# A change to a kernel

A Trainium2 kernel in Tile. Each change is traced through the code before it is run; then its result is given, and at the end why.

## The inputs

From the reference program:

~~~python
D_MODEL = 2048
BATCH = 1
SEQ = 256
DEPTH = 2
HEAD_DIM = 64
N_Q_HEADS = 16
N_KV_HEADS = 4
Q_PER_KV = N_Q_HEADS // N_KV_HEADS
ATTN_WIDTH = N_Q_HEADS * HEAD_DIM
KV_WIDTH = N_KV_HEADS * HEAD_DIM
WINDOW = 128
BLOCK = 128
ROPE_THETA = 10000.0
SGU_GROUPS = 8
SGU_GROUP_DIM = 128
SGU_WIDTH = SGU_GROUPS * SGU_GROUP_DIM
CHUNK = 128
N_BRANCHES = 2
D_FF = ((-(-8 * D_MODEL // 3) + 255) // 256) * 256
IN_WIDTH = ATTN_WIDTH + 2 * KV_WIDTH + 2 * SGU_WIDTH + N_BRANCHES * D_MODEL
EPS = 1e-6
kernel_name = "hybrid_gated_swa_sgu_block"
_drawn_inputs = setup_inputs
def setup_inputs(seed: int = 0) -> dict:
    key = jax.random.key(seed)
    ks = jax.random.split(key, 17)
    D = D_MODEL
    def nrm(k, shape, scale):
        return jax.random.normal(k, shape, jnp.float32) * scale
    return {
        "x": nrm(ks[0], (BATCH, SEQ, D), 1.0),
        "mix_norm": 1.0 + nrm(ks[1], (DEPTH, D), 0.02),
        "w_in": nrm(ks[2], (DEPTH, D, IN_WIDTH), D ** -0.5),
        "q_norm": 1.0 + nrm(ks[3], (DEPTH, HEAD_DIM), 0.02),
        "k_norm": 1.0 + nrm(ks[4], (DEPTH, HEAD_DIM), 0.02),
        "sinks": nrm(ks[5], (DEPTH, N_Q_HEADS), 0.5),
        "sgu_ln_g": 1.0 + nrm(ks[6], (DEPTH, SGU_WIDTH), 0.02),
        "sgu_ln_b": nrm(ks[7], (DEPTH, SGU_WIDTH), 0.02),
        "w_spatial": nrm(ks[8], (DEPTH, SGU_GROUPS, CHUNK, CHUNK), 0.5 * CHUNK ** -0.5),
        "b_spatial": 1.0 + nrm(ks[9], (DEPTH, SGU_GROUPS, CHUNK), 0.02),
        "w_attn_branch": nrm(ks[10], (DEPTH, ATTN_WIDTH, D), ATTN_WIDTH ** -0.5),
        "w_sgu_branch": nrm(ks[11], (DEPTH, SGU_WIDTH, D), SGU_WIDTH ** -0.5),
        "w_out": nrm(ks[12], (DEPTH, D, D), D ** -0.5),
        "ffn_norm": 1.0 + nrm(ks[13], (DEPTH, D), 0.02),
        "w_gate": nrm(ks[14], (DEPTH, D, D_FF), D ** -0.5),
        "w_up": nrm(ks[15], (DEPTH, D, D_FF), D ** -0.5),
        "w_down": nrm(ks[16], (DEPTH, D_FF, D), D_FF ** -0.5),
    }
def setup_inputs(seed=0):
    import zlib
    import numpy as np
    out = dict(_drawn_inputs(seed))
    spreads = {}
    factors = {'mix_norm': 4.044,
     'q_norm': 8.0,
     'k_norm': 8.0,
     'sinks': 197.044,
     'sgu_ln_g': 24.456,
     'sgu_ln_b': 24.146,
     'b_spatial': 5.525,
     'ffn_norm': 10.292}
    for name, (base, spread) in spreads.items():
        noise = np.random.default_rng([zlib.crc32(name.encode()), seed]).standard_normal(out[name].shape)
        drawn = base * np.exp(spread * noise) if base else spread * noise
        out[name] = __import__('jax').numpy.asarray(drawn.astype(out[name].dtype))
    for name, factor in factors.items():
        out[name] = (out[name] * factor).astype(out[name].dtype)
    return out
~~~

## The kernel

This version passes the check below. Parts that the changes do not touch are left out, as marked.

~~~python
from contextlib import ExitStack
import concourse.bass as bass
import concourse.tile as tile
from concourse import mybir
from concourse.masks import make_identity
from concourse._compat import with_exitstack
F32 = mybir.dt.float32
F32R = mybir.dt.float32r
AF = mybir.ActivationFunctionType
ALU = mybir.AluOpType
AX = mybir.AxisListType
P = 128
NT = 2
S = P * NT
D = 2048
DEPTH = 2
HD = 64
NQ = 16
NKV = 4
QW = NQ * HD
KVW = NKV * HD
G = 8
SW = G * P
FF = 5632
CW = 512
NCH = D // CW
EPS = 1e-6
B = 32
W_LOAD = 7
ROUNDS = ((0, 4), (4, 8), (8, 11))
WINO = 0
WINO_NORM = 5, 6, 8, 9, 10, 11
WINO_IN = 6, 7, 8, 12, 13, 14
WINO_FIRST = 6, 7, 8, 9, 10, 11
WINO_MIX = 6, 7, 9, 10, 11, 13
WINO_HID = 11, 12, 17, 18, 19, 20
WINO_END = 9, 10, 12, 13, 14, 15
W_SPLIT = 4
X_FETCH = 2
HID_TWO = (1, 2, 2), (0, 0, 0), (1, 0, 0), (0, 0, 2), (1, 0, 2), (1, 1, 2),
W_HID = 15
FFN_TWO = (1, 0), (1, 1), (1, 2), (2, 0), (2, 1), (2, 2), (1, 3), (0, 2)
W_TWO = 17
W_SUM = 6
W_FIRST, N_FIRST = 3, 10
N_WARM = 8
K_TURN = 7
Q_TURN = 7
W_TURN = 9
SCORES = (17, 22, 27, 32), (37, 42, 47, 52)
V_GELU, V_STEP = 4, 6
U_GELU, U_MIX, U_TURN = 7, (3, 9), (32, 39)
VALUES = (34, 44), (54, 64)
LOAD_BY = (2, 4, 5, 5)
FIRST_PART = [[(("kv", 0),), (("q", 0),)] + early + [(("v", 0),), (("v", 1),), (("gate", 1), ("u", 0)), (("u", 1), ("gate", 2)),
                                                  (("gate", 3), ("gate", 4))]
              for early in ([(("q", 1),), (("gate", 0),)], [(("q", 1), ("gate", 0))])]
@with_exitstack
def hybrid_trunk(ctx: ExitStack, tc: tile.TileContext, x, mix_norm, w_in, q_norm, k_norm, sinks,
                 sgu_ln_g, sgu_ln_b, w_spatial, b_spatial, w_attn_branch, w_sgu_branch, w_out,
                 ffn_norm, w_gate, w_up, w_down, cosine, sine, out):
    nc = tc.nc
    const = ctx.enter_context(tc.tile_pool(name="const", bufs=1))
    lay = ctx.enter_context(tc.tile_pool(name="lay", bufs=1))
    big = ctx.enter_context(tc.tile_pool(name="big", bufs=31))
    wraw = ctx.enter_context(tc.tile_pool(name="wraw", bufs=5))
    wsp = ctx.enter_context(tc.tile_pool(name="wsp", bufs=4))
    tmp = ctx.enter_context(tc.tile_pool(name="tmp", bufs=4))
    small = ctx.enter_context(tc.tile_pool(name="small", bufs=4))
    ps_acc = ctx.enter_context(tc.tile_pool(name="ps_acc", bufs=4, space=bass.MemoryType.PSUM))
    ps_tr = ctx.enter_context(tc.tile_pool(name="ps_tr", bufs=2, space=bass.MemoryType.PSUM))
    ps_at = ctx.enter_context(tc.tile_pool(name="ps_at", bufs=2, space=bass.MemoryType.PSUM))
    names = [0]
    def nm(s):
        names[0] += 1
        return f"{s}_{names[0]}"
    def slot(shape, dt=F32, name="s"):
        return big.tile(shape, dt, tag="s4", name=nm(name))
    def temp(shape=(P, CW), name="t"):
        return tmp.tile(list(shape), F32, tag="t2", name=nm(name))
    def tiny(n, name, bufs=None):
        return small.tile([P, n], F32, tag=f"{name}{n}", name=nm(name), bufs=bufs)
    def cols_of(w_ap, n):
        return [w_ap[:, j * CW:(j + 1) * CW] for j in range(n)]
    O_KV, O_U, O_V, O_GATE = QW, QW + 2 * KVW, QW + 2 * KVW + SW, QW + 2 * KVW + 2 * SW
    NF = FF // CW
    class Plan:
        def __init__(self, key, head, body):
            self.key, self.head, self.body = key, head, body
            self.left = len(head) + len(body)
            self.paired, self.first = bool(head), False
            self.opened, self.acc, self.calls = set(), {}, None
            for e in head + body:
                e["plan"] = self
            for e in body:
                if e["tag"] == "G":
                    self.last_g = e
    raw_no = [0]
    def load_of(w, h, tag="raw"):
        raw_no[0] += 1
        return raw_no[0], w, h, tag
    def half(w, h, tag):
        ld = load_of(w, h)
        return dict(tag=tag, h=h, loads=[ld], src=ld[0])
    def single(key, w):
        return Plan(key, [], [half(w, h, "X") for h in range(w.shape[0] // (2 * P))])
    def rows_of(raw, w, h):
        if w.shape[0] != QW or not any(w is a for a in by_heads):
            return [(raw, w[2 * h * P:2 * (h + 1) * P, :].rearrange("(k p) n -> p k n", p=P))]
        rows = w.rearrange("(c a k d) n -> c a d k n", c=2, a=2, d=HD)
        k = 2 * (h % 2)
        return [(raw[a * HD:(a + 1) * HD], rows[h // 2, a, :, k:k + 2]) for a in range(2)]
    def pair(key, wa, wb, by_unit=False, last_later=False, two=False):
        head, p3 = [], []
        both = (WINO, WINO + 1) if two else (WINO,)
        for w in both:
            h1, h2 = 2 * w, 2 * w + 1
            l11, l12, l21, l22 = (load_of(m, h, t if w == WINO else "slot")
                                  for m, h, t in ((wa, h1, "k11"), (wb, h1, "k12"), (wa, h2, "k21"), (wb, h2, "k22")))
            k11, k12, k21, k22 = l11[0], l12[0], l21[0], l22[0]
            head.append([dict(tag="P1", loads=[l11, l12], src=k11),
                         dict(tag="P5", loads=[], sums=[(k11, k12, k11)], src=k11),
                         dict(tag="P2", loads=[l21, l22], src=k21),
                         dict(tag="P6", loads=[], sums=[(k11, k22, k11)], src=k11),
                         dict(tag="P7", loads=[], sums=[(k12, k22, k12)], src=k12),
                         dict(tag="P4", loads=[], sums=[(k21, k21, k11)], src=k21)])
            p3.append(dict(tag="P3", loads=[], src=k22))
            for e in head[-1] + p3[-1:]:
                e["unit"], e["done"] = w, w == both[-1]
        head = [e for es in zip(*head) for e in es]
        rest = [h for h in range(wa.shape[0] // (2 * P)) if h // 2 not in both]
        g, u = [half(wa, h, "G") for h in rest], [half(wb, h, "U") for h in rest]
        body = g[:3] + p3 + g[3:] + u
        g[1]["then"] = "open"
        if last_later:
            body = g[:2] + p3 + u[:2] + g[2:] + u[2:]
        if by_unit:
            body = g[:2] + p3 + u[:2]
            g[0]["then"] = g[1].pop("then")
            for i in range(2, len(rest), 2):
                body += g[i:i + 2] + u[i:i + 2]
        return Plan(key, head, body)
    plans, by_heads = [], []
    for l in range(DEPTH):
        wl = w_in[l]
        def of_in(kind, c):
            o = {"kv": O_KV, "q": 0, "v": O_V, "u": O_U, "gate": O_GATE}[kind] + c * CW
            return wl[:, o:o + CW]
        for f in FIRST_PART[l]:
            plans.append((single if len(f) == 1 else pair)(("in", l), *(of_in(*c) for c in f)))
        by_heads += cols_of(w_attn_branch[l], NCH)
        c_ = by_heads[-NCH:]
        plans += [pair(("att", l), c_[0], c_[1])] + [single(("att", l), w) for w in c_[2:]]
        plans[-3].first = True
        c_ = cols_of(w_sgu_branch[l], NCH)
        plans += [pair(("in", l), of_in("gate", 5), of_in("gate", 6)), pair(("sgu", l), c_[0], c_[1]),
                  single(("in", l), of_in("gate", 7)), single(("sgu", l), c_[2]), single(("sgu", l), c_[3])]
        c_ = cols_of(w_out[l], NCH)
        plans += [pair(("mix", l), c_[j], c_[j + 1], last_later=j == 0) for j in range(0, NCH, 2)]
        for r, (f0, f1) in enumerate(ROUNDS):
            for f in range(f0, f1):
                plans.append(pair(("ffn", l), w_gate[l, :, f * CW:(f + 1) * CW], w_up[l, :, f * CW:(f + 1) * CW], f == 0,
                                  two=(r, f - f0) in FFN_TWO))
            c_ = cols_of(w_down[l, f0 * CW:f1 * CW, :], NCH)
            plans += [pair(("hid", l, r), c_[j], c_[j + 1], j == 0, two=(l, r, j) in HID_TWO) for j in range(0, NCH, 2)]
    entries = []
    for p in plans:
        if p.head:
            h, n = p.head, 9 if len(p.head) > 6 else 6 if len(ahead.body) > 5 else 4
            t = [entries.pop() for _ in range(n)][::-1]
            if n == 9:
                order = t[:1] + h[:2] + t[1:3] + h[2:4] + t[3:5] + h[6:8] + h[4:6] + t[5:7] + h[8:10] + t[7:9] + h[10:]
                for i in range(2):
                    h[2 + i]["loads"], h[4 + i]["loads"] = h[4 + i]["loads"], []
            elif n == 6:
                order = [t[0], h[0], t[1], h[1], t[2], t[3], h[3], h[2], t[4], h[4], t[5], h[5]]
            else:
                order = [h[0], t[0], h[1], t[1], h[3], h[2], t[2], h[4], t[3], h[5]]
                if ahead.paired:
                    order = [t[0], h[0], t[1], h[1], t[2], h[3], h[2], h[4], t[3], h[5]]
            if n != 9:
                ahead_of = order[order.index(h[3]) - 1]
                ahead_of["loads"] = ahead_of["loads"] + h[2]["loads"]
                h[2]["loads"] = []
            entries += order
        entries += p.body
        ahead = p
    class Stream:
        def __init__(self):
            self.raws, self.parts = {}, []
            self.asked = self.summed = self.at = 0
        def load(self, upto):
            while self.asked < min(upto, len(entries)):
                for key, w, h, tag in entries[self.asked]["loads"]:
                    raw = (slot([P, 2, CW], name="raw") if tag == "slot" else
                           wraw.tile([P, 2, CW], F32, tag=tag, name=nm("raw"), bufs=None if tag == "raw" else 1))
                    for dst, src in rows_of(raw, w, h):
                        if self.raws:
                            self.loaded = nc.sync.dma_start(dst, src)
                        else:
                            for i in range(2):
                                self.loaded = nc.sync.dma_start(dst[:, i:i + 1], src[:, i:i + 1])
                    self.raws[key] = raw
                self.asked += 1
        def add(self, upto):
            while self.summed < min(upto, len(entries)):
                for d, x, y in entries[self.summed].get("sums", ()):
                    with tc.issue_after(self.last.ins):
                        self.last = nc.vector.tensor_tensor(out=self.raws[d], in0=self.raws[x], in1=self.raws[y],
                                                            op=ALU.subtract)
                self.summed += 1
        def split(self, upto):
            while len(self.parts) < min(upto, len(entries)):
                e = entries[len(self.parts)]
                raw = self.raws[e["src"]]
                hi = wsp.tile([P, 2, CW], F32R, tag="hi", name=nm("whi"))
                lo = wsp.tile([P, 2, CW], F32R, tag="lo", name=nm("wlo"))
                one = len(self.parts) < 2
                for i in ([slice(0, 1), slice(1, 2)] if one else [slice(0, 2)]):
                    if not self.parts and i.start == 0:
                        nc.vector.tensor_copy(hi[:, i, :], raw[:, i, :])
                    else:
                        self.high = nc.scalar.activation(hi[:, i, :], raw[:, i, :], AF.Copy)
                    self.last = nc.vector.tensor_tensor(out=lo[:, i, :], in0=raw[:, i, :], in1=hi[:, i, :].bitcast(F32),
                                            op=ALU.subtract)
                self.parts.append((hi, lo))
        def next(self):
            self.load(self.at + W_LOAD)
            self.split(self.at + (W_FIRST if self.at < N_FIRST else W_SPLIT))
            self.add(self.at + W_SUM)
            self.at += 1
            return self.parts[self.at - 1]
    stream = Stream()
    steps = []
    slot_no = [0]
    def after(n, fn):
        steps.append((slot_no[0] + n, fn))
    def tick():
        slot_no[0] += 1
        due = [s for s in steps if s[0] <= slot_no[0]]
        steps[:] = [s for s in steps if s[0] > slot_no[0]]
        for _, fn in sorted(due, key=lambda s: s[0]):
            with tc.issue_after(stream.last.ins):
                fn()
    def x_rows(dram, c):
        return dram[0, :, c * CW:(c + 1) * CW].rearrange("(t p) n -> p t n", p=P)
    kept_x = ctx.enter_context(tc.tile_pool(name="kept_x", bufs=1, space=bass.MemoryType.DRAM))
    held_x = [kept_x.tile([P, NT, CW], F32, tag=f"x{c}", name=f"held_x{c}") for c in range(NCH)]
    xs = [wraw.tile([P, NT, CW], F32, tag=t, name=nm("x"), bufs=1) for t in ("k11", "k12", "k21", "k22")]
    for c in range(NCH):
        for t in range(NT):
            nc.sync.dma_start(xs[c][:, t, :], x[0, t * P:(t + 1) * P, c * CW:(c + 1) * CW])
        stream.load(LOAD_BY[c])
    first_rows = temp((16, P), "first_rows")
    nc.scalar.dma_start(first_rows, mix_norm[0].rearrange("(k p) -> k p", p=P))
    ident = const.tile([P, P], F32, name="ident")
    make_identity(nc, ident)
    warm = temp((P, P), "warm")
    nc.vector.memset(warm, 0.0)
    table = const.tile([P, 1], F32, name="table")
    nc.scalar.activation(table, warm[:, :1], AF.Copy)
    pw_ = ps_at.tile([P, P], F32, tag="at", name="pwarm")
    for i in range(N_WARM):
        nc.tensor.matmul(pw_, warm, warm, start=True, stop=True)
    pf = ps_at.tile([P, CW], F32, tag="at", name="pf")
    nc.tensor.transpose(pf[:, :16], first_rows, ident[:16, :16])
    first_cols = temp((P, 16), "first_cols")
    nc.vector.tensor_copy(first_cols, pf[:, :16])
    neg_half = const.tile([P, 24], F32, name="neg_half")
    nc.gpsimd.memset(neg_half, -0.5)
    held = const.tile([P, 1], F32, name="held")
    hold = nc.gpsimd.tensor_copy(held, xs[2][:, 1, :1])
    def later(dst, src):
        with tc.issue_after(hold.ins):
            nc.gpsimd.dma_start(dst, src)
    def bcast(dst, row):
        later(dst, row.unsqueeze(0).to_broadcast([P, row.shape[0]]))
    def rsqrt(dst, src, n):
        nc.gpsimd.tensor_tensor(out=dst, in0=src, in1=neg_half[:, :n], op=ALU.pow)
    units_at = {}
    turn_of = [0]
    debt, odd = [0], [False]
    def block(units, h, t):
        k, tt = 2 * (h % 2), slice(t * P, (t + 1) * P)
        return units[h // 2][0][:, k:k + 2, tt], units[h // 2][1][:, k:k + 2, tt]
    def banks(p, which):
        if which not in p.acc:
            other = p.paired and p.key[0] != "in" and which == "a" and not p.first
            if other or p.key[0] == "in":
                odd[0] = other and not odd[0]
            pool, tag = (ps_at, "at") if other and odd[0] else (ps_acc, "acc")
            p.acc[which] = [pool.tile([P, CW], F32, tag=tag, name=nm("acc")) for _ in range(NT)]
        return p.acc[which]
    def add_product(p, ps, u, w, low_first=False):
        (uh, ul), (hi, lo) = u, w
        first = id(ps) not in p.opened
        p.opened.add(id(ps))
        for kk in range(2):
            a, b = uh[:, kk, :], ul[:, kk, :]
            for n, part in enumerate((lo, hi) if low_first else (hi, lo)):
                nc.tensor.matmul(ps, a, part[:, kk, :], start=first and kk + n == 0, stop=False, skip_group_check=True)
            nc.tensor.matmul(ps, b, hi[:, kk, :], start=False, stop=kk == 1, skip_group_check=True)
    def step():
        e = entries[stream.at]
        p, tag = e["plan"], e["tag"]
        units = units_at[p.key]
        w = stream.next()
        if tag in "XGU":
            ps = banks(p, "b" if tag == "U" else "a")
            todo = [(ps[t], block(units, e["h"], t)) for t in range(NT)]
        else:
            which, t, form = {"P1": ("a", 1, (0, 0)), "P2": ("a", 0, (1, 0)), "P6": ("a", 1, 1), "P7": ("a", 1, 2),
                              "P4": ("a", 1, (1, 1)), "P5": ("a", 0, 0), "P3": ("b", 0, 3)}[tag]
            todo = [(banks(p, which)[t], tuple(x[:, form] for x in units[e["unit"]][2:]) if isinstance(form, int)
                     else block(units, 2 * e["unit"] + form[0], form[1]))]
        for ps, u in todo:
            add_product(p, ps, u, w, tag in ("P4", "P7"))
# ... lines 318 to 320 left out
        elif tag == "P5":
            p.kept = slot([P, 2, CW], name="kept")
            nc.scalar.activation(p.kept[:, 1, :], a[0], AF.Copy)
            nc.scalar.activation(a[0], a[1], AF.Copy)
# ... lines 325 to 333 left out
        if p.left == 0 and p.paired:
            p.calls[1](b)
        debt[0] += len(todo)
        if debt[0] >= 2:
            debt[0] -= 2
            if p.left or p.paired:
                tick()
    def run(key):
        p = plans[turn_of[0]]
        turn_of[0] += 1
        assert p.key == key
        return p
    def product(key):
        p = run(key)
        while p.left:
            step()
        return p.acc["a"]
    def product_pair(key, on_a, on_b):
        p = run(key)
        p.calls = (on_a, on_b)
        while p.left:
            step()
    def turn(dst, src, queue):
        box = slot([P, 4, 4, NT, B], name="box")
        iv = src.rearrange("p t (k j c) -> p t k j c", j=4, c=B)
        def blocks(t):
            nc.vector.transpose(box[:, :, :, t, :].rearrange("p j k r -> p k j r"), iv[:, t])
        def gather():
            for j in range(4):
                for i in range(4):
                    q = queue if queue is not None else (nc.sync, nc.gpsimd)[i % 2]
                    q.dma_start(dst[j * B:(j + 1) * B, i], box[i * B:(i + 1) * B, j])
        blocks(0)
        after(1, lambda: (blocks(1), gather()))
    def transposed(units, c, src, cols=None, on_pe=False, wino=None, again=False, queue=nc.gpsimd, late=0):
        uh, ul = units[c] if again else (slot([P, 4, S], F32R, "uh"), slot([P, 4, S], F32R, "ul"))
        def view(ap):
            return ap.rearrange("p k (t i r) -> p (k t) i r", t=NT, r=B)
# ... lines 372 to 385 left out
        if on_pe:
            for b in range(2):
                pt = ps_tr.tile([P, 2, S], F32, tag="tr", name=nm("pt"))
# ... lines 389 to 392 left out
                parts(2 * b, 2, lambda k, step, pt=pt: view(pt[:, k:k + step, :]))
            units[c] = (uh, ul)
            return
        tt = slot([P, 4, 4, NT, B], name="tt")
        turn(tt, src, queue)
        def blocks_of(k0):
            return lambda k, step: tt[:, :, k0 + k:k0 + k + step].rearrange("p i k t r -> p (k t) i r")
        if not wino:
            def done():
                parts(2, 2, blocks_of(2))
                units[c] = (uh, ul)
            after(6 + late, lambda: parts(0, 2, blocks_of(0)))
            after(7 + late, done)
            return
        flat = {}
        def scaled(k0):
            if k0 == 0:
                flat["a"] = slot([P, 4, S], name="flat")
            for k in range(k0, k0 + 2):
                nc.scalar.activation(view(flat["a"][:, k:k + 1, :]), blocks_of(k)(0, 1), AF.Copy,
                                     scale=1.0 if cols is None else cols[:, k:k + 1])
        def split_(h, l, f):
            nc.scalar.activation(h, f, AF.Copy)
            nc.vector.tensor_tensor(out=l, in0=f, in1=h.bitcast(F32), op=ALU.subtract)
        def whole():
            if not again:
                split_(uh, ul, flat["a"])
                units[c] = (uh, ul)
        def sums(n):
            if n == 0:
                flat["s"] = slot([P, 4, 2, P], name="sums")
            ss = flat["s"]
            a11, a12, a21, a22 = (flat["a"][:, 2 * k:2 * k + 2, t * P:(t + 1) * P] for t in range(NT) for k in range(2))
            for o, x0, x1, op in ((0, a21, a22, ALU.add), (1, ss[:, 0], a11, ALU.subtract),
                                  (2, a11, a21, ALU.subtract), (3, a12, ss[:, 1], ALU.subtract))[2 * n:2 * n + 2]:
                nc.vector.tensor_tensor(out=ss[:, o], in0=x0, in1=x1, op=op)
        def finished():
            sh = slot([P, 4, 2, P], F32R, "sh")
            sl = slot([P, 4, 2, P], F32R, "sl")
            split_(sh, sl, flat["s"])
            units[c] = (uh, ul, sh, sl)
        for n, fn in zip(wino, (lambda: scaled(0), lambda: scaled(2), whole,
                                lambda: sums(0), lambda: sums(1), finished)):
            after(n, fn)
    def summed(units, c, at):
        uh, ul = units[c]
        flat = slot([P, 4, S], name="flat")
        nc.vector.tensor_tensor(out=flat, in0=uh.bitcast(F32), in1=ul.bitcast(F32), op=ALU.add)
        ss = slot([P, 4, 2, P], name="sums")
        a11, a12, a21, a22 = (flat[:, 2 * k:2 * k + 2, t * P:(t + 1) * P] for t in range(NT) for k in range(2))
        def sums(n):
            for o, x0, x1, op in ((0, a21, a22, ALU.add), (1, ss[:, 0], a11, ALU.subtract),
                                  (2, a11, a21, ALU.subtract), (3, a12, ss[:, 1], ALU.subtract))[2 * n:2 * n + 2]:
                nc.vector.tensor_tensor(out=ss[:, o], in0=x0, in1=x1, op=op)
        def finished():
            sh = slot([P, 4, 2, P], F32R, "sh")
            sl = slot([P, 4, 2, P], F32R, "sl")
            nc.scalar.activation(sh, ss, AF.Copy)
            nc.vector.tensor_tensor(out=sl, in0=ss, in1=sh.bitcast(F32), op=ALU.subtract)
            units[c] = (uh, ul, sh, sl)
        after(at[0], lambda: sums(0))
        after(at[1], lambda: sums(1))
        after(at[2], finished)
    class Norm:
        def __init__(self, cols, soon=False):
            self.cols, self.soon = cols, soon
            self.ss = [tiny(NCH, f"ss{t}", 2) for t in range(NT)]
            self.units, self.x = [None] * NCH, [None] * NCH
        def squares(self, c):
            for t in range(NT):
                junk = temp(name="junk")
                nc.scalar.activation(junk, self.x[c][:, t, :], AF.Square,
                                     accum_out=self.ss[t][:, c:c + 1])
        def unit(self, c, on_pe=False, again=False, queue=nc.gpsimd, late=0):
            transposed(self.units, c, self.x[c], cols=self.cols[:, 4 * c:4 * c + 4],
                       on_pe=on_pe, again=again, queue=queue, late=late,
                       wino=WINO_FIRST if again else None if c != WINO or on_pe else WINO_IN if self.soon else WINO_NORM)
        def finish(self):
            self.r, self.rh = [], []
            for t in range(NT):
                v = tiny(1, f"var{t}", 2)
                nc.vector.tensor_reduce(out=v, in_=self.ss[t], axis=AX.X, op=ALU.add)
                nc.vector.tensor_scalar(out=v, in0=v, scalar1=1.0 / D, scalar2=EPS, op0=ALU.mult, op1=ALU.add)
                r_ = tiny(1, f"rstd{t}", 2)
                rsqrt(r_, v, 1)
                rh = tiny(1, f"rhalf{t}", 2)
                nc.vector.tensor_scalar(out=rh, in0=r_, scalar1=0.5, scalar2=None, op0=ALU.mult)
                self.r.append(r_)
                self.rh.append(rh)
    norm = Norm(first_cols)
    norm.x = xs
    units_at["in", 0] = norm.units
    norm.unit(0, True)
    stream.split(W_FIRST)
    after(1, lambda: norm.unit(1, True))
    after(3, lambda: norm.unit(2, True))
    after(5, lambda: norm.unit(3, True))
    def squared(c):
        with tc.issue_after(stream.high.ins):
            norm.squares(c)
    for c in range(NCH):
        after(3 + c, lambda c=c: squared(c))
    after(7, lambda: norm.finish())
    after(10, lambda: summed(norm.units, WINO, (1, 2, 4)))
    mask = const.tile([P, P], F32, name="mask")
    nc.gpsimd.memset(mask, 0.0)
    nc.gpsimd.affine_select(mask, mask, pattern=[[-1, P]], base=0, channel_multiplier=1,
                            compare_op=ALU.is_ge, fill=-1e30)
    causal = const.tile([P, P], F32, name="causal")
    nc.gpsimd.memset(causal, 1.0)
    nc.gpsimd.affine_select(causal, causal, pattern=[[1, P]], base=0, channel_multiplier=-1, compare_op=ALU.is_ge, fill=0.0)
    cs = const.tile([P, NT, HD // 2], F32, name="cs")
    sn = const.tile([P, NT, HD // 2], F32, name="sn")
    later(cs, cosine.rearrange("(t p) h -> p t h", p=P))
    later(sn, sine.rearrange("(t p) h -> p t h", p=P))
    NB = DEPTH * D // P
    NV = 2 * NB + DEPTH * G
    vrows = temp((NV, P), "vrows")
    def rows():
        later(vrows[:NB, :], mix_norm.rearrange("l (k p) -> (l k) p", p=P))
        later(vrows[NB:2 * NB, :], ffn_norm.rearrange("l (k p) -> (l k) p", p=P))
        later(vrows[2 * NB:, :], b_spatial.rearrange("l g i -> (l g) i"))
    vcols = const.tile([P, NV], F32, name="vcols")
    def mix_cols(l):
        return vcols[:, l * 16:(l + 1) * 16]
    def ffn_cols(l):
        return vcols[:, NB + l * 16:NB + (l + 1) * 16]
    def columns():
        pv = ps_tr.tile([P, CW], F32, tag="tr", name="pv")
        nc.tensor.transpose(pv[:, :NV], vrows, ident[:NV, :NV])
        nc.vector.tensor_copy(vcols, pv[:, :NV])
    after(11, columns)
    H2 = HD // 2
    class Layer:
        def __init__(self, l):
            self.l = l
            self.wr = [None] * 2
            self.gn = lay.tile([P, 2, HD], F32, tag="gn", name=f"gn{l}")
            bcast(self.gn[:, 0, :], q_norm[l])
            bcast(self.gn[:, 1, :], k_norm[l])
            self.snk = lay.tile([P, NQ], F32, tag="snk", name=f"snk{l}")
            bcast(self.snk, sinks[l])
# ... lines 535 to 549 left out
        def tables(self, i):
# ... lines 551 to 553 left out
            ca = lay.tile([P, NT, 2, H2], F32, tag=f"ca{i}", name=f"ca{l}_{i}")
            sa = lay.tile([P, NT, 2, H2], F32, tag=f"sa{i}", name=f"sa{l}_{i}")
# ... lines 556 to 564 left out
        def signs(self):
            l, gn = self.l, self.gn
            self.nsnk = lay.tile([P, NQ], F32, tag="nsnk", name=f"nsnk{l}")
            nc.vector.tensor_scalar(out=self.nsnk, in0=self.snk, scalar1=-1.0, scalar2=None, op0=ALU.mult)
            nc.vector.tensor_scalar(out=gn[:, 0, :], in0=gn[:, 0, :], scalar1=HD ** -0.5, scalar2=None, op0=ALU.mult)
            self.rope = []
        def spatial(self):
            self.wsT = slot([P, G, P], name="wsT")
            for b in range(2):
                pw = ps_tr.tile([P, 4, P], F32, tag="tr", name=nm("pw"))
                for g in range(4):
                    nc.tensor.transpose(pw[:, g, :], self.wr[b][:, g, :], ident)
                nc.vector.tensor_copy(self.wsT[:, 4 * b:4 * b + 4, :], pw)
    layer = [None] * DEPTH
    def prepare(l):
        layer[l] = pl = Layer(l)
        after(5, lambda: pl.tables(0))
        after(6, lambda: pl.tables(1))
    def fetch_large(pl):
        for n, i in ((13, 2), (17, 3), (21, 0), (25, 1)):
            after(n, lambda i=i: pl.fetch(i))
        after(34, pl.spatial)
    class Attention:
        def __init__(self, pl):
            self.pl = pl
            self.qT = [None] * 2
            self.attT = [None] * 2
            self.pT, self.out = {}, {}
            self.exps = stream.high
        def rotate(self, src, n, rope, outs):
            ca, sa = rope
            v3 = src.rearrange("p t (n d) -> p t n d", d=HD)
            sq = slot([P, NT, n, HD], name="sq")
            rq = tiny(NT * n, "rq")
            def norms():
                nc.scalar.activation(sq.rearrange("p t n d -> p t (n d)"), src, AF.Square)
                ssq = tiny(NT * n, "ssq")
                nc.vector.tensor_reduce(out=ssq, in_=sq.rearrange("p t n d -> p (t n) d"), axis=AX.X, op=ALU.add)
                nc.vector.tensor_scalar(out=ssq, in0=ssq, scalar1=1.0 / HD, scalar2=EPS, op0=ALU.mult, op1=ALU.add)
                rsqrt(rq, ssq, NT * n)
            def scaled():
                nc.vector.tensor_tensor(
                    out=v3, in0=v3, op=ALU.mult,
                    in1=rq.rearrange("p (t n) -> p t n", n=n).unsqueeze(3).to_broadcast([P, NT, n, HD]))
            def swapped():
                for hf in range(2):
                    nc.vector.tensor_tensor(
                        out=sq[:, :, :, hf * H2:(hf + 1) * H2], in0=v3[:, :, :, (1 - hf) * H2:(2 - hf) * H2],
                        in1=sa[:, :, hf, :].unsqueeze(2).to_broadcast([P, NT, n, H2]), op=ALU.mult)
            def straight():
                nc.vector.tensor_tensor(
                    out=v3, in0=v3, op=ALU.mult,
                    in1=ca.rearrange("p t a h -> p t (a h)").unsqueeze(2).to_broadcast([P, NT, n, HD]))
            def joined():
                for o in (outs or [v3]):
                    nc.vector.tensor_tensor(out=o, in0=v3, in1=sq, op=ALU.add)
            for i, step in enumerate((norms, scaled, swapped, straight, joined)):
                after(1 + i, step)
        def keys(self, kv):
            self.kv = kv
            kd = slot([P, NT, NKV, 2, HD], name="kd")
            self.rotate(kv[:, :, :KVW], NKV, self.pl.rope[1], [kd[:, :, :, j, :] for j in range(2)])
            self.kT = slot([P, 4, NKV, NT, B], name="kT")
            after(K_TURN, lambda: turn(self.kT, kd.rearrange("p t n a d -> p t (n a d)"), nc.sync))
            after(K_TURN, lambda: nc.vector.tensor_tensor(out=kv[:, 0, :KVW], in0=kv[:, 1, KVW:], in1=kv[:, 0, KVW:],
                                                          op=ALU.subtract))
        def queries(self, c, q):
            self.rotate(q, NQ // 2, self.pl.rope[0], None)
            self.qT[c] = slot([P, 4, S], name="qT")
            self.attT[c] = None
            after(Q_TURN, lambda: self.turn_queries(c, q))
            if c == 0:
                self.base = slot_no[0]
            gone = slot_no[0] - self.base
            for t in range(NT):
                for i in range(2):
                    after(SCORES[c][2 * t + i] - gone, lambda t=t, g=2 * c + i: self.scores(t, g))
                after(VALUES[c][t] - gone, lambda t=t: self.values(t, c))
        def turn_queries(self, c, q):
            tt = slot([P, 4, 4, NT, B], name="tt")
            def ordered(k):
                nc.scalar.activation(self.qT[c][:, k:k + 2].rearrange("p k (t i r) -> p (k t) i r", t=NT, r=B),
                                     tt[:, :, k:k + 2].rearrange("p i k t r -> p (k t) i r"), AF.Copy)
            turn(tt, q, nc.sync)
            after(5, lambda: ordered(0))
            after(6, lambda: ordered(2))
        def scores(self, t, g):
# ... lines 652 to 655 left out
            for j in range(2):
                pscore = ps_at.tile([P, 2, S], F32, tag="at", name=nm("psc"))
                for i in range(2):
                    pair = 2 * g + i
                    nc.tensor.matmul(pscore[:, i, :nk],
                                     self.qT[pair // 4][j * HD:(j + 1) * HD, pair % 4, t * P:(t + 1) * P],
                                     self.kT[j * HD:(j + 1) * HD, :, g, :t + 1, :].rearrange("p i t r -> p t i r"),
                                     start=True, stop=True)
# ... lines 664 to 672 left out
            nc.vector.scalar_tensor_tensor(out=nm_, in0=mx, scalar=-1.0, in1=nsnk[:, 4 * g:4 * g + 4],
                                           op0=ALU.mult, op1=ALU.min)
            es = tiny(4, "es")
            nc.vector.tensor_tensor(out=es, in0=nm_, in1=snk[:, 4 * g:4 * g + 4], op=ALU.add)
# ... lines 677 to 689 left out
        def weights(self, t, g, pr4):
            if g % 2 == 0:
                self.pT[t, g // 2] = [slot([P, 2, 4, P], name="pT") for _ in range(t + 1)]
            pT = self.pT[t, g // 2]
            pt = ps_tr.tile([P, 4, P], F32, tag="tr", name=nm("ppt"))
            for h in range(4):
                nc.tensor.transpose(pt[:, h, :], pr4[:, h, :], ident)
            nc.scalar.activation(pT[0][:, g % 2], pt, AF.Copy)
            if t == 1:
                nc.vector.tensor_tensor(out=pT[1][:, g % 2], in0=pt, in1=causal.unsqueeze(1).to_broadcast([P, 4, P]),
                                        op=ALU.mult)
        def values(self, t, c):
            if t == 0:
                self.out[c] = slot([P, 4, S], F32R, "uh"), slot([P, 4, S], F32R, "ul")
            units = self.out[c]
            po = ps_at.tile([P, 4, P], F32, tag="at", name=nm("po"))
            pT = self.pT[t, c]
            for k in range(t + 1):
                for a in range(2):
                    v = (1 - k) * KVW + (2 * c + a) * HD
                    nc.tensor.matmul(po[a * HD:(a + 1) * HD], self.kv[:, 0, v:v + HD], pT[k][:, a],
                                     start=k == 0, stop=k == t)
            uh, ul = (x[:, :, t * P:(t + 1) * P] for x in units)
            nc.scalar.activation(uh, po, AF.Copy)
            nc.vector.tensor_tensor(out=ul, in0=po, in1=uh.bitcast(F32), op=ALU.subtract)
            if t == NT - 1:
                self.attT[c] = units
    class Spatial:
        def __init__(self, pl, nrm):
            self.pl, self.nrm = pl, nrm
            self.vt, self.ut, self.sguT = [None] * 2, [None] * 2, [None] * 2
        def half(self, ps, name):
            dst = slot([P, NT, CW], name=name)
            for t in range(NT):
                nc.scalar.activation(dst[:, t, :], ps[t], AF.Copy, scale=self.nrm.r[t])
            return dst
        def gelu(self, both):
            last = self.att.exps
            for dst in both:
                for t in range(NT):
                    with tc.issue_after(last.ins):
                        last = nc.scalar.activation(dst[:, t, :], dst[:, t, :], AF.Gelu_apprx_tanh)
            self.att.exps = last
        def v(self, c, ps):
            self.vt[c] = self.half(ps, "v")
            if c == 0:
                return
            after(V_GELU, lambda: self.gelu(self.vt))
            for i in range(4):
                after(V_GELU + 1 + V_STEP * i, lambda i=i: self.center(i // 2, i % 2))
# ... lines 740 to 752 left out
        def scaled(self, c, t, mv, rv):
            vt = self.vt[c]
            for g in range(4):
                nc.vector.tensor_scalar(out=vt[:, t, g * P:(g + 1) * P], in0=vt[:, t, g * P:(g + 1) * P],
                                        scalar1=mv[:, 2 * g:2 * g + 1], scalar2=rv[:, g:g + 1],
                                        op0=ALU.subtract, op1=ALU.mult)
            after(1, lambda: self.shifted(c, t))
        def shifted(self, c, t):
            vt = self.vt[c]
            sl = slice(c * CW, (c + 1) * CW)
            nc.vector.tensor_tensor(out=vt[:, t, :], in0=vt[:, t, :], in1=self.pl.lng[:, sl], op=ALU.mult)
            nc.vector.tensor_tensor(out=vt[:, t, :], in0=vt[:, t, :], in1=self.pl.lnb[:, sl], op=ALU.add)
        def u(self, c, ps):
            self.ut[c] = self.half(ps, "u")
            if c == 0:
                return
            after(U_GELU, lambda: self.gelu(self.ut))
            for i, ut in enumerate(self.ut):
                for b in range(2):
                    after(U_GELU + U_MIX[i] + 2 * b, lambda i=i, b=b, ut=ut: self.mix(i, b, ut))
                after(U_TURN[i], lambda i=i, ut=ut: transposed(self.sguT, i, ut, queue=nc.sync,
                                                               wino=WINO_FIRST if i == WINO else None))
        def mix(self, c, b, ut):
            pg = ps_at.tile([P, 2, NT, P], F32, tag="at", name=nm("psg"))
# ... lines 777 to 780 left out
            for i in range(2):
# ... lines 782 to 785 left out
                nc.vector.scalar_tensor_tensor(out=u, in0=pg[:, i], scalar=vcols[:, bc:bc + 1], in1=u,
                                               op0=ALU.add, op1=ALU.mult)
    def residual(key, nxt=None, scale=1.0, store=False, first=False):
        xt = {}
        def fetched(j):
            xt[j] = slot([P, NT, CW], name="x")
            nc.gpsimd.dma_start(xt[j], x_rows(x, j) if first else held_x[j])
        def chunk(j, sums):
            if j not in xt:
                part = slot([P, NT, CW], name="part")
                for t in range(NT):
                    nc.scalar.activation(part[:, t, :], sums[t], AF.Copy)
                nc.gpsimd.dma_start(held_x[j], part, accum_op=ALU.add)
                return
            for t in range(NT):
                n = 2 if store and j == NCH - 1 else 1
                w = CW // n
                for i in range(n):
                    sl = slice(i * w, (i + 1) * w)
                    nc.vector.scalar_tensor_tensor(out=xt[j][:, t, sl], in0=sums[t][:, sl], scalar=scale,
                                                   in1=xt[j][:, t, sl], op0=ALU.mult, op1=ALU.add)
                    if store:
                        eng = nc.sync if i == 0 else nc.scalar
                        eng.dma_start(out[0, t * P:(t + 1) * P, j * CW + i * w:j * CW + (i + 1) * w], xt[j][:, t, sl])
            if nxt is not None:
                nxt.x[j] = xt[j]
                after(5, lambda: nc.gpsimd.dma_start(held_x[j], xt[j]))
                last = j == NCH - 1 and not nxt.soon
                after(1 if last else 2, lambda: nxt.unit(j, j > 1 and nxt.soon, queue=None if last or j == 1 and nxt.soon or j == WINO and not nxt.soon else nc.gpsimd,
                                                         late=-2 if last else 0))
                after(3, lambda: nxt.squares(j))
                if j == NCH - 1:
                    after(4, lambda: nxt.finish())
                    if not nxt.soon:
                        after(W_TWO, lambda: summed(nxt.units, WINO + 1, (1, 2, 4)))
        for j in range(0, NCH, 2):
            if j == 0 and (nxt is not None or store):
                for i in range(NCH):
                    after(X_FETCH + i, lambda i=i: fetched(i))
            product_pair(key, lambda sums: chunk(j, sums), lambda sums: chunk(j + 1, sums))
        return nxt
    prepare(0)
    rows()
    for l in range(DEPTH):
        gates = {}
        att, spa = Attention(layer[l]), Spatial(layer[l], norm)
        spa.att = att
        units_at["att", l], units_at["sgu", l] = att.attT, spa.sguT
        fetch_large(layer[l])
        def taken(kind, c):
            def by(ps):
                if kind in ("v", "u"):
                    (spa.v if kind == "v" else spa.u)(c, ps)
                    return
                dst = slot([P, NT, CW], name=kind)
                for t in range(NT):
                    nc.scalar.activation(dst[:, t, :], ps[t], AF.Tanh if kind == "gate" else AF.Copy,
                                         scale=(norm.rh if kind == "gate" else norm.r)[t])
                if kind == "gate":
                    gates[c] = dst
                else:
                    att.keys(dst) if kind == "kv" else att.queries(c, dst)
            return by
        def projected(*chunks):
            if len(chunks) == 2:
                product_pair(("in", l), taken(*chunks[0]), taken(*chunks[1]))
            else:
                taken(*chunks[0])(product(("in", l)))
                tick()
        for chunks in FIRST_PART[l]:
            if chunks == FIRST_PART[l][-1]:
                after(1, lambda: summed(att.attT, WINO, (1, 2, 4)))
            projected(*chunks)
        def gated(j, ps):
            ga = gates[j]
            for t in range(NT):
                nc.vector.scalar_tensor_tensor(out=ga[:, t, :], in0=ga[:, t, :], scalar=1.0, in1=ps[t],
                                               op0=ALU.add, op1=ALU.mult)
        product_pair(("att", l), lambda ps: gated(0, ps), lambda ps: gated(1, ps))
        for j in range(2, NCH):
            gated(j, product(("att", l)))
            tick()
        mT = units_at["mix", l] = [None] * NCH
        nxt = Norm(ffn_cols(l))
        units_at["ffn", l] = nxt.units
        def merged(j, ps):
            ga, gb = gates[j], gates[NCH + j]
            for t in range(NT):
                nc.vector.scalar_tensor_tensor(out=gb[:, t, :], in0=gb[:, t, :], scalar=1.0, in1=ps[t],
                                               op0=ALU.add, op1=ALU.mult)
                nc.vector.tensor_tensor(out=ga[:, t, :], in0=ga[:, t, :], in1=gb[:, t, :], op=ALU.add)
            after(2 + 2 * (j == NCH - 1), lambda j=j, ga=ga: transposed(mT, j, ga, on_pe=j == NCH - 1,
                                                                   wino=WINO_MIX if j == WINO else None,
                                                                   queue=None if j in (1, 2) else nc.gpsimd,
                                                                   late=4 if j == 1 else 0))
        projected(("gate", 5), ("gate", 6))
        product_pair(("sgu", l), lambda ps: merged(0, ps), lambda ps: merged(1, ps))
        projected(("gate", 7))
        for j in range(2, NCH):
            merged(j, product(("sgu", l)))
            tick()
        norm = residual(("mix", l), nxt, scale=0.5, first=l == 0)
        if l + 1 < DEPTH:
            after(28, lambda: prepare(l + 1))
        def hidden(hT, c):
            hid = slot([P, NT, CW], name="hid")
            def on_gate(g):
                for t in range(NT):
                    nc.scalar.activation(hid[:, t, :], g[t], AF.Silu, scale=norm.r[t])
            def on_up(up):
                for t in range(NT):
                    nc.vector.scalar_tensor_tensor(out=hid[:, t, :], in0=up[t], scalar=norm.r[t], in1=hid[:, t, :],
                                                   op0=ALU.mult, op1=ALU.mult)
                pe, soon = c == len(hT) - 1 == 2 and l == DEPTH - 1, c == 3 or c > 0 and len(hT) == 3
                after(3 if pe else 1 if soon else 2,
                      lambda: transposed(hT, c, hid, on_pe=pe, wino=None if c != WINO else WINO_HID if len(hT) == 4 else WINO_END,
                                         queue=None if soon else nc.gpsimd, late=-2 if c == 3 or c == 2 and len(hT) == 3 else 4 if c == 1 and len(hT) == 4 else 2 if c == 2 else 0))
            product_pair(("ffn", l), on_gate, on_up)
            if c == WINO + 1 and any((l, r, j) in HID_TWO for j in (0, 2)):
                after(W_HID if f1 < NF else W_HID - 7, lambda: summed(hT, c, (1, 2, 4)))
        for r, (f0, f1) in enumerate(ROUNDS):
            hT = units_at["hid", l, r] = [None] * (f1 - f0)
# ... lines 908 to 911 left out
            elif l + 1 < DEPTH:
                norm = Norm(mix_cols(l + 1), True)
                units_at["in", l + 1] = norm.units
                residual(("hid", l, r), norm)
            else:
                residual(("hid", l, r), store=True)
_INS = ['x', 'mix_norm', 'w_in', 'q_norm', 'k_norm', 'sinks', 'sgu_ln_g', 'sgu_ln_b', 'w_spatial', 'b_spatial',
        'w_attn_branch', 'w_sgu_branch', 'w_out', 'ffn_norm', 'w_gate', 'w_up', 'w_down']
_OUTS = [((1, S, D), 'float32')]
def kernel(**inputs):
# ... lines 922 to 925 left out
    from concourse.bass_utils import run_bass_kernel_spmd as _run
    nc = _bacc.Bacc("TRN2", target_bir_lowering=False, num_devices=1)
    arrays, args = {}, []
    def give(name, a):
        arrays[f"in_{name}_dram"] = a
        args.append(nc.dram_tensor(f"in_{name}_dram", a.shape, _mybir.dt.from_np(a.dtype), kind="ExternalInput").ap())
# ... lines 932 to 938 left out
    for i, (shape, dtype) in enumerate(_OUTS):
        dt = _mybir.dt.from_np(_np.dtype(dtype))
        args.append(nc.dram_tensor(f"out_{i}_dram", shape, dt, kind="ExternalOutput").ap())
# ... lines 942 to 946 left out
~~~

## The check

Each version is built for the chip and then run in the instruction-level simulator with its race detector on. The run must end, and the outputs must be finite and agree with the reference within bounds. A version can fail by a data race, a semaphore race, a deadlock, NaN or inf, wrong values, a read of memory that it has not written, or a refusal by the build. The simulator fills memory that was never written with NaN and refuses most reads of bytes that still belong to an earlier tile. Tile gives a tile its slot at its first write; tiles of one tag take their slots in the order in which the code first writes them, while other ready work may be reordered; a deadlock over slots is found when the kernel is built.

## Change 1, to the kernel above

~~~diff
--- before.py
+++ after.py
@@ -43,6 +43,8 @@
 W_TWO = 17
 W_SUM = 6
 W_FIRST, N_FIRST = 3, 10
+IN_TWO = ((("gate", 1), ("u", 0)), (("gate", 3), ("gate", 4)))
+AWAY, BACK = (0, 1, 2), 4
 N_WARM = 8
 K_TURN = 7
 Q_TURN = 7
@@ -147,7 +149,10 @@
             o = {"kv": O_KV, "q": 0, "v": O_V, "u": O_U, "gate": O_GATE}[kind] + c * CW
             return wl[:, o:o + CW]
         for f in FIRST_PART[l]:
-            plans.append((single if len(f) == 1 else pair)(("in", l), *(of_in(*c) for c in f)))
+            if len(f) == 1:
+                plans.append(single(("in", l), of_in(*f[0])))
+            else:
+                plans.append(pair(("in", l), *(of_in(*c) for c in f), two=f in IN_TWO))
         by_heads += cols_of(w_attn_branch[l], NCH)
         c_ = by_heads[-NCH:]
         plans += [pair(("att", l), c_[0], c_[1])] + [single(("att", l), w) for w in c_[2:]]
@@ -166,10 +171,11 @@
     entries = []
     for p in plans:
         if p.head:
-            h, n = p.head, 9 if len(p.head) > 6 else 6 if len(ahead.body) > 5 else 4
+            h, n = p.head, min(9, len(ahead.body)) if len(p.head) > 6 else 6 if len(ahead.body) > 5 else 4
             t = [entries.pop() for _ in range(n)][::-1]
-            if n == 9:
-                order = t[:1] + h[:2] + t[1:3] + h[2:4] + t[3:5] + h[6:8] + h[4:6] + t[5:7] + h[8:10] + t[7:9] + h[10:]
+            if n > 7:
+                order = t[:n - 8] + h[:2] + t[n - 8:n - 6] + h[2:4] + t[n - 6:n - 4] + h[6:8] + h[4:6]
+                order += t[n - 4:n - 2] + h[8:10] + t[n - 2:] + h[10:]
                 for i in range(2):
                     h[2 + i]["loads"], h[4 + i]["loads"] = h[4 + i]["loads"], []
             elif n == 6:
@@ -178,7 +184,7 @@
                 order = [h[0], t[0], h[1], t[1], h[3], h[2], t[2], h[4], t[3], h[5]]
                 if ahead.paired:
                     order = [t[0], h[0], t[1], h[1], t[2], h[3], h[2], h[4], t[3], h[5]]
-            if n != 9:
+            if n < 8:
                 ahead_of = order[order.index(h[3]) - 1]
                 ahead_of["loads"] = ahead_of["loads"] + h[2]["loads"]
                 h[2]["loads"] = []
@@ -245,6 +251,7 @@
     def x_rows(dram, c):
         return dram[0, :, c * CW:(c + 1) * CW].rearrange("(t p) n -> p t n", p=P)
     kept_x = ctx.enter_context(tc.tile_pool(name="kept_x", bufs=1, space=bass.MemoryType.DRAM))
+    away = [kept_x.tile([P, NT, CW], F32, tag=f"g{c}", name=f"away{c}") for c in AWAY]
     held_x = [kept_x.tile([P, NT, CW], F32, tag=f"x{c}", name=f"held_x{c}") for c in range(NCH)]
     xs = [wraw.tile([P, NT, CW], F32, tag=t, name=nm("x"), bufs=1) for t in ("k11", "k12", "k21", "k22")]
     for c in range(NCH):
@@ -843,9 +850,15 @@
                                          scale=(norm.rh if kind == "gate" else norm.r)[t])
                 if kind == "gate":
                     gates[c] = dst
+                    if c in AWAY:
+                        after(1, lambda: nc.gpsimd.dma_start(away[c], dst))
+                        gates[c] = None
                 else:
                     att.keys(dst) if kind == "kv" else att.queries(c, dst)
             return by
+        def back(c):
+            gates[c] = slot([P, NT, CW], name="gate")
+            nc.gpsimd.dma_start(gates[c], away[c])
         def projected(*chunks):
             if len(chunks) == 2:
                 product_pair(("in", l), taken(*chunks[0]), taken(*chunks[1]))
@@ -855,6 +868,10 @@
         for chunks in FIRST_PART[l]:
             if chunks == FIRST_PART[l][-1]:
                 after(1, lambda: summed(att.attT, WINO, (1, 2, 4)))
+                for c in AWAY:
+                    after(BACK + c, lambda c=c: back(c))
+            if chunks == (("v", 0),):
+                after(1, lambda: summed(norm.units, WINO + 1, (1, 2, 4)))
             projected(*chunks)
         def gated(j, ps):
             ga = gates[j]
~~~

### Trace

1. Hunks in order.
 - Constants `IN_TWO`, `AWAY`, `BACK`.
 - `pair(..., two=f in IN_TWO)` for (gate1,u0) and (gate3,gate4): two Winograd units, k-loads of unit 1 in tag s4.
 - Merge: `n = min(9, len(ahead.body))`, slices by `n`; the `n < 8` branch.
 - Three DRAM tiles `away`, tags g0..g2.
 - `taken`: gates 0,1,2 stored to `away` one tick later, and `gates[c] = None`.
 - `back(c)`: new s4 slot and a load.
 - Scheduling of `back` and of `summed(norm.units, WINO + 1, ...)`.

2. Entry counts. w_in has 2048 rows, so 8 halves. A single has 8 body entries. An ordinary pair has a head of 6 and a body of 6+6+1=13; a two pair has a head of 12 and a body of 4+4+2=10. For (gate1,u0) `ahead` is v1, body 8, so n=8: `t[:0]+h[:2]+t[0:2]+h[2:4]+t[2:4]+h[6:8]+h[4:6]+t[4:6]+h[8:10]+t[6:]+h[10:]`. All 8 t and 12 h appear once. For (gate3,gate4) `ahead` has body 13, so n=9, and the slices reduce to the old ones. Older two pairs have `ahead` bodies of at least 9 (round 2 hid: 4+4+1=9), so n stays 9 there.

3. In-place weight sums at n=8. Positions: P1 0,1; P5 4,5; P6 8,9; P2 10,11; P7 14,15; P4 18,19. `add(at+6)` follows `split(at+4)`, so the sum for entry i comes after the split of i-2. k11 is split for P1 at 0 and rewritten for P5 at 4; rewritten again for P6 at 8 after the split at 4; k21 is split at 10 and rewritten for P4 at 18. k12 is rewritten for P7 only after P5's sum has read it. The k21/k22 loads moved to P5's entries come before P6. All distances exceed 2, so the order of reads and writes holds.

4. Who makes `units[1][2:]`? P5 of unit 1 reads `units[e["unit"]][2:]`. `summed` starts at tick 1 of v0 and its last part comes at tick 5. v0 is a single with 8 ticks and no head interleaved, because v1 has no head. The pair's heads start after v0. `uh, ul = units[c]` needs a 2-tuple: in layer 0 `norm.unit(1, True)` set one; in layer 1 `c != WINO` gives `wino=None`, so `done` sets one, several parts earlier. The lambda's `norm` is still the layer's input norm.

5. The spill. `dst` and `c` are locals of `by` and `taken`, so the late lambda stores the right tile. gate2 is the last one: `p.calls[1](b)` runs at the end of (u1,gate2), with the store one tick on; `back(2)` is 4+2=6 ticks into the next part. The store is therefore traced first. Both are DMAs on the gpsimd queue, and the Trainium skill's DMA page says two DMAs on one queue are not ordered. The order must come from the dependency on the tile `away[c]`, which the framework turns into a semaphore wait; the same covers the layer 1 rewrite after the layer 0 read. The `dst` slot is released only after the store. Shapes match, [P,2,512] F32 to the same, a plain copy.

6. Is a None gate read? `gated(0)` runs in the att pair. The last part has about ten more entries after its early heads, so ticks 4, 5 and 6 pass before it ends. `merged` reads `gates[j]` later still. Closed by `after(BACK + c, ...)`.

7. PSUM banks, v1 with (gate1,u0). "in" products all use tag acc, 4 banks. First writes: a[1] at P1, v1's two, a[0] at P5. v0's two banks are emptied by `taken` before the heads, so at most four are live.

8. PSUM banks after a two pair. For (u1,gate2), `ahead.body` has 10 > 5, so n=6, and the last six are P3 of unit 1, g3, u0..u3. Order: t0=P3, h0=P1 of the new pair, t1=g3. Before, the last six were six U entries, and all G were done. Now h0 wants a fifth acc bank, while a (awaiting g3) and b (P3 writes it) hold four. The att pair after (gate3,gate4) is `first`, so it uses acc too and meets the same. ffn pairs avoid this by alternating with "at". Does it lock?

9. Follow what g3 needs. Its matmuls use hi/lo tiles; with 4 bufs, P3, h0, g3 and h1 are in flight, so g3's parts exist without h0's matmul. g3 writes the already owned a banks. Its callback copies a into a gate slot; no earlier s4 tile in the code waits on h0, since the non-two head loads no s4 raws. The split of u1's entry (three after g3) waits for h0's hi buffer, but the a evacuation is emitted by the callback, outside `tick`, so no `issue_after` edge ties it to that split. With ready work allowed past a write that lacks a slot, g3 runs, a is freed, and h0 follows. The cost is a stall. A cycle would arise only if the tensor queue were held in code order at h0; the scheduling rule given lets ready work pass.

10. s4 pressure. Unit 1's lasting sums add two slots, plus two while they are made; each two pair adds four raw slots for a time, and any extra kept tile lies in partly unseen lines. The spill takes gates 0 to 2 out meanwhile. At `back` time the head's raws, save the one P3 reads, are used up, and sh/sl of unit 1 are released at P3. The later state matches the old one. The total cannot be formed, because `fetch` and others are left out.

11. Tick shifts. A two pair takes 7+8=15 ticks against 15.5. From q0 the last part starts near 68 in layer 0 and near 66 in layer 1; `values(1,0)` is at 44, so `summed(att.attT, WINO)` finds its tuple. u1's turn at 32 plus wino 11 is 43, while the sgu pair's P5 comes about 48 ticks after u1's callback. So small a shift does not close that margin.

12. Numerics: the same form already serves ffn units 0 and 1, and `summed` rebuilds from uh+ul. The "done" handling lies in left-out lines, but ffn two pairs pass through them.

13. Forecast: a pass. The riskiest new access is the P1 write of the pair after a two pair, which asks for a fifth acc bank; g3, already owning its banks, releases them through `p.calls` without needing h0. A slot deadlock there or in s4 is the main rival.

Verdict before the run: it passes the check (chance of passing: 64 in 100).

### Result

The version deadlocked.

~~~text
DeadlockException: Deadlock detected!
Tile snk1_5551 (needed by I-5552, InstDMACopy from kernel.py::282) is waiting for a slot of tag 'snk' of pool 'lay' (bufs=1); all of that tag's slots are held by snk0_206.
Tile raw_408_2053 (needed by I-2054, InstDMACopy from kernel.py::205) is waiting for a slot of tag 'k12' of pool 'wraw' (bufs=1); all of that tag's slots are held by raw_328_1680.
Tile raw_407_2051 (needed by I-2052, InstDMACopy from kernel.py::205) is waiting for a slot of tag 'k11' of pool 'wraw' (bufs=1); all of that tag's slots are held by raw_327_1678.
Tile raw_439_2179 (needed by I-2180, InstDMACopy from kernel.py::205) is waiting for a slot of tag 'k21' of pool 'wraw' (bufs=1); all of that tag's slots are held by raw_355_1801.
Tile raw_440_2181 (needed by I-2182, InstDMACopy from kernel.py::205) is waiting for a slot of tag 'k22' of pool 'wraw' (bufs=1); all of that tag's slots are held by raw_356_1803.
Tile acc_364_1835 (needed by I-1836, InstMatmult from kernel.py::308) is waiting for a slot of tag 'acc' of pool 'ps_acc' (bufs=4); all of that tag's slots are held by acc_244_1302, acc_245_1303, acc_336_1726, acc_337_1727.
Tile whi_366_1844 (needed by I-1846, InstActivation from kernel.py::229) is waiting for a slot of tag 'hi' of pool 'wsp' (bufs=4); all of that tag's slots are held by whi_340_1744, whi_357_1805, whi_359_1815, whi_361_1829.
Tile raw_398_1995 (needed by I-1996, InstDMACopy from kernel.py::205) is waiting for a slot of tag 'raw' of pool 'wraw' (bufs=5); all of that tag's slots are held by raw_354_1799, raw_365_1842, raw_373_1886, raw_388_1955, raw_391_1969.
If the tiles on a line above must be live at the same time, raise bufs= for their tag or give some of them another tag.
  line 959, in kernel: with _tile.TileContext(nc, schedule_with_timeline_sim=True) as tc, tc.manual_schedule(engines={_mybir.EngineType.PE}):
~~~

## Trying a fix

Step 8 saw the fifth bank; step 9 wrongly let g3 pass. The message's last line shows `manual_schedule` for PE, so TensorE keeps code order. `acc_364` is `a[1]` of (u1, gate2), wanted by P1. `acc_244`/`acc_245` are (gate1, u0)'s a banks, `acc_336`/`acc_337` its b banks. `two=f in IN_TWO` leaves P3, g3, u0..u3 as the tail, and the n=6 merge puts P1 before g3, which must free a. The k, hi, raw and snk lines likely follow. The att pair after (gate3, gate4) meets the same. (gate3, gate4) itself, merged with n=9, puts both P1 before g4 and g5 of (u1, gate2). A repair must finish G before P1 wherever both use acc; reordering there spares the at banks.

~~~diff
--- before.py
+++ after.py
@@ -175,5 +175,6 @@
             t = [entries.pop() for _ in range(n)][::-1]
             if n > 7:
-                order = t[:n - 8] + h[:2] + t[n - 8:n - 6] + h[2:4] + t[n - 6:n - 4] + h[6:8] + h[4:6]
+                m = n - 6 if ahead.paired and p.key[0] == "in" else n - 8
+                order = t[:m] + h[:2] + t[m:n - 6] + h[2:4] + t[n - 6:n - 4] + h[6:8] + h[4:6]
                 order += t[n - 4:n - 2] + h[8:10] + t[n - 2:] + h[10:]
                 for i in range(2):
@@ -181,4 +182,6 @@
             elif n == 6:
                 order = [t[0], h[0], t[1], h[1], t[2], t[3], h[3], h[2], t[4], h[4], t[5], h[5]]
+                if len(ahead.head) > 6 and (p.first or p.key[0] == "in"):
+                    order[1:5] = [t[1], h[0], t[2], h[1]]
             else:
                 order = [h[0], t[0], h[1], t[1], h[3], h[2], t[2], h[4], t[3], h[5]]
~~~

At all three joins the last G entry now precedes P1, so its callback frees two acc banks first. P5 stands two entries after P1 in each new order, and P6 at least two after P5, which is just what the split-before-sum rule needs; later head positions stay. Ticks shift by one or so. The main risk is s4: its total rests partly on unseen lines, and the first deadlock may have hidden a shortage among its 31 slots. Chance of passing: 66 in 100.

The patched version passed the check.

The run confirms the patched order as a whole; it was not run on a chip. No run tested the hunk for ("gate", 3), ("gate", 4), or the att join, alone. That g3's callback frees `a`, and that both b banks are held by then, rests partly on left-out lines. The patch cures the fault: both two-unit pairs and the spill stay. It gives up starting P1 ahead of the last G entries at those three joins.

## Why change 1 failed

Tensor-engine instructions keep code order here, by `tc.manual_schedule(engines={_mybir.EngineType.PE})`. A matmul that takes a new accumulator bank must therefore stand after the matmuls whose evacuation frees it. Before the change, every paired tail that an "in" pair or the first att pair was merged into had its `a` products complete: ordinary paired bodies end in six U entries. The other tails belonged to singles, whose own products hold only two banks. FFN two pairs rely on `banks` alternating `a` between `ps_acc` and `ps_at`.

On a chip. The build stops while the instructions are being ordered, so no program exists and nothing reaches a chip.

The trace in hindsight. Step 8 found the fault: "Now h0 wants a fifth acc bank" with `a` awaiting g3. Step 9 then closed it with "With ready work allowed past a write that lacks a slot, g3 runs", though it named the opposite case itself: a cycle if the tensor queue is held in code order. That g3's hi/lo parts exist is right and does not help. The printed code gave a warning: outside "in", `banks` moves every second such `a` to `ps_at`, except in a `first` pair, so that a new pair's `a` need not wait for the preceding pair's banks. Step 13 repeats the error.

Steps 2 and 8 also missed a site. For ("gate", 3), ("gate", 4), n is 9, and "the slices reduce to the old ones" puts both P1 entries before g4 and g5. The patched version reorders this join too, but no run shows it deadlocking by itself. The s4 deadlock named as rival is not in the message, and the patched version passes with the same s4 pool.

To carry over. When a change interleaves one product's first matmul into the tail of another, list the entries before it and count live accumulator banks; if the bank it needs is freed only by a matmul placed after it, do not assume that the tensor engine will be reordered.
